# A change to a kernel

A Trainium2 kernel in Tile. Each change is traced through the code before it is run; then its result is given, and at the end why.

## The inputs

From the reference program:

~~~python
D_MODEL = 1024
BATCH = 1
SEQ = 2048
DEPTH = 1
GRID_W = 64
CTX_LEN = 256
HG_DIM = 128
HG_WIDTH = D_MODEL // 2
HG_HEADS = HG_WIDTH // HG_DIM
MLP_WIDTH = D_MODEL - HG_WIDTH
MLP_HEADS = 4
MLP_DIM = MLP_WIDTH // MLP_HEADS
MLP_CHUNK = 128
SCAN_CHUNK = 32
MIX_WIDTH = HG_WIDTH + MLP_WIDTH
PROJ_WIDTH = 5 * HG_WIDTH + 2 * MLP_WIDTH
D_FF = 2816
CONV_W = 3
EPS = 1e-6
kernel_name = "hybrid_hgrn2_gmlp_dit_prefix"
_drawn_inputs = setup_inputs
def setup_inputs(seed: int = 0) -> dict:
    key = jax.random.key(seed)
    ks = jax.random.split(key, 22)
    nrm = jax.random.normal
    L, D, F = DEPTH, D_MODEL, D_FF
    return {
        "x": nrm(ks[0], (BATCH, SEQ, D), jnp.float32),
        "c": nrm(ks[1], (BATCH, D), jnp.float32),
        "ctx": nrm(ks[2], (BATCH, CTX_LEN, D), jnp.float32),
        "c_ctx": nrm(ks[3], (D,), jnp.float32),
        "w_ada": nrm(ks[4], (L, D, 6 * D), jnp.float32) * (0.5 * D ** -0.5),
        "b_ada": nrm(ks[5], (L, 6 * D), jnp.float32) * 0.02,
        "norm_mix": 1.0 + 0.1 * nrm(ks[6], (L, D), jnp.float32),
        "norm_ffn": 1.0 + 0.1 * nrm(ks[7], (L, D), jnp.float32),
        "w_in": nrm(ks[8], (L, D, PROJ_WIDTH), jnp.float32) * D ** -0.5,
        "lb_logits_fwd": nrm(ks[9], (L, HG_WIDTH), jnp.float32),
        "lb_logits_bwd": nrm(ks[10], (L, HG_WIDTH), jnp.float32),
        "hg_norm": 1.0 + 0.1 * nrm(ks[11], (L, HG_WIDTH), jnp.float32),
        "sgu_norm_g": 1.0 + 0.1 * nrm(ks[12], (L, MLP_WIDTH), jnp.float32),
        "sgu_norm_b": 0.02 * nrm(ks[13], (L, MLP_WIDTH), jnp.float32),
        "w_spatial": nrm(ks[14], (L, MLP_HEADS, MLP_CHUNK, MLP_CHUNK), jnp.float32) * MLP_CHUNK ** -0.5,
        "b_spatial": 1.0 + 0.1 * nrm(ks[15], (L, MLP_HEADS, MLP_CHUNK), jnp.float32),
        "w_out": nrm(ks[16], (L, MIX_WIDTH, D), jnp.float32) * MIX_WIDTH ** -0.5,
        "w_up": nrm(ks[17], (L, D, 2 * F), jnp.float32) * D ** -0.5,
        "conv_w": nrm(ks[18], (L, CONV_W, CONV_W, F), jnp.float32) / CONV_W,
        "conv_b": 0.02 * nrm(ks[19], (L, F), jnp.float32),
        "w_down": nrm(ks[20], (L, F, D), jnp.float32) * F ** -0.5,
        "norm_final": 1.0 + 0.1 * nrm(ks[21], (D,), jnp.float32),
    }
def setup_inputs(seed=0):
    import zlib
    import numpy as np
    out = dict(_drawn_inputs(seed))
    spreads = {}
    factors = {'ctx': 200.0,
     'c_ctx': 123.725,
     'hg_norm': 3.737,
     'sgu_norm_g': 3.804,
     'sgu_norm_b': 25.181,
     'b_spatial': 3.641,
     'conv_b': 8.0}
    for name, (base, spread) in spreads.items():
        noise = np.random.default_rng([zlib.crc32(name.encode()), seed]).standard_normal(out[name].shape)
        drawn = base * np.exp(spread * noise) if base else spread * noise
        out[name] = __import__('jax').numpy.asarray(drawn.astype(out[name].dtype))
    for name, factor in factors.items():
        out[name] = (out[name] * factor).astype(out[name].dtype)
    return out
~~~

## The kernel

This version passes the check below. Parts that the changes do not touch are left out, as marked.

~~~python
from contextlib import ExitStack
import numpy as np
import concourse.bass as bass
from concourse import mybir
from concourse.masks import make_identity
from concourse._compat import with_exitstack
F32 = mybir.dt.float32
F32R = mybir.dt.float32r
BF16 = mybir.dt.bfloat16
U8 = mybir.dt.uint8
AF = mybir.ActivationFunctionType
ALU = mybir.AluOpType
PSUM = bass.MemoryType.PSUM
DRAM = bass.MemoryType.DRAM
P = 128
D = 1024
NK = D // P
SEQ = 2048
TH = SEQ // 2
NCH = TH // P
CTX = 256
HW = 512
NH = 4
FF = 2816
NF = FF // P
GW = 64
# ... lines 27 to 29 left out
SB = 32
NB_ = LV.index(SB)
AL = 512
# ... lines 33 to 36 left out
        same = (i[:, None] // (2 * b)) == (i[None, :] // (2 * b))
        opp = (i[:, None] // b) != (i[None, :] // b)
        m.append(same & opp)
    m.append(np.eye(P, dtype=bool))
    return np.ascontiguousarray(np.stack(m, 1).reshape(P, 8 * P).astype(np.float32))
def view(t, off, dims):
    return bass.AP(t.tensor, t.offset + off, [list(t.ap[0])] + [list(d) for d in dims])
# ... lines 44 to 46 left out
    def matmul(self, out, lhsT, rhs, **kw):
        n = 1
        for _, count in rhs.ap[1:]:
            n *= count
        if lhsT.ap[1][1] < P and out.ap[0][1] == lhsT.ap[1][1]:
            self.t += 2 * (n / 1200 + 0.016) / 4
        else:
            self.t += n / 2400 + 0.0135 if rhs.dtype == F32R else 2 * max(0.112, n / 1200 + 0.005)
        return self.engine.matmul(out, lhsT, rhs, **kw)
    def transpose(self, out, in_, identity):
        self.t += 0.109
        return self.engine.transpose(out, in_, identity)
@with_exitstack
def tile_trunk(ctx, tc, x, c, cx, c_ctx, w_ada, b_ada, norm_mix, norm_ffn, w_in, hg_norm, sgu_g, sgu_b,
               w_sp, b_sp, w_out, w_up, conv_w, conv_b, w_down, norm_final, masks, out):
    nc = tc.nc
    V, S, G, T = nc.vector, nc.scalar, nc.gpsimd, Tensor(nc.tensor)
    ld = nc.sync.dma_start
    st = nc.sync.dma_start
    pin = tc.keep_in_program_order
    x = x[0]
    w_ada, w_in, w_out, w_up, w_down = w_ada[0], w_in[0], w_out[0], w_up[0], w_down[0]
    cst = ctx.enter_context(tc.tile_pool(name="cst", bufs=1))
    dr = ctx.enter_context(tc.tile_pool(name="dr", bufs=1, space=DRAM))
    ident = cst.tile([P, P], F32, name="ident")
# ... lines 72 to 87 left out
    xl_d = dr.tile([P, NK, TH], F32, name="xl_d")
    wo_d = dr.tile([P, NK, 2, D], F32, name="wo_d")
# ... lines 90 to 98 stand in the diff
        keep(S.copy(hi, raw))
        (eng or G).tensor_sub(lo, raw, hi.bitcast(F32))
    def mm3(ps, lhi, llo, rhi, rlo, first, last):
        T.matmul(ps, lhi, rhi, start=first, stop=False)
        T.matmul(ps, lhi, rlo, start=False, stop=False)
        T.matmul(ps, llo, rhi, start=False, stop=last)
    class Pump:
        def __init__(self):
            self.tasks, self.soon, self.at = [], [], 0.0
        def add(self, g):
            self.tasks.append(g)
        def later(self, fn, wait):
            self.soon.append((T.t + wait, fn))
        def step(self):
            while self.tasks:
                try:
                    wait = next(self.tasks[0])
                except StopIteration:
                    self.tasks.pop(0)
                    continue
                self.at = T.t + wait
                return
        def slot(self):
            due = [fn for at, fn in self.soon if at <= T.t]
            self.soon = [e for e in self.soon if e[0] > T.t]
            for fn in due:
                fn()
            if self.tasks and T.t >= self.at:
                self.step()
        def drain(self):
            while self.tasks:
                self.step()
        def flush(self):
            while self.soon:
# ... lines 133 to 141 stand in the diff
        ps = es1.enter_context(tc.tile_pool(name="ps1", bufs=1, space=PSUM, reuse_waits="tile"))
        p1 = es1.enter_context(tc.tile_pool(name="p1", bufs=1, reuse_waits="tile"))
        pm = es1.enter_context(tc.tile_pool(name="pm", bufs=1, reuse_waits="tile"))
        pk = esk.enter_context(tc.tile_pool(name="pk", bufs=1, side="right", reuse_waits="tile"))
        ph = esh.enter_context(tc.tile_pool(name="ph", bufs=1, side="right", reuse_waits="tile"))
# ... lines 147 to 154 left out
            return ps.tile([P, 512], F32, tag=tag, name=tag, bufs={"pj": 3, "sc": 2, "mi": 3}[tag])
        raws, turn = {"w": [0, 1, 2], "b": [1, 2]}, {"w": 0, "b": 0}
        def raw_tile(use="b"):
            turn[use] += 1
            return p1.tile([P, D], F32, tag=f"raw{raws[use][(turn[use] - 1) % len(raws[use])]}", name="raw")
# ... lines 160 to 184 left out
        def put(dst, src, wait=2.5):
            hg_q.later(lambda: pin(st(dst, src)), wait)
        def x_sums():
            return pm.tile([P, 8], F32, tag="xss", name="xss", bufs=2)
        def x_square(xs, ss, i0=0, keep=pin):
# ... lines 190 to 192 left out
        def x_scale(xs, ss, keep=pin):
# ... lines 194 to 202 left out
        def x_mod(pt, k, hi, lo, n, eng):
            fl = pm.tile([P, 512], F32, tag="sig", name="xfl", bufs=2)
            modulate(fl[:, :n], pt, 0, k, eng)
            split(hi, lo, fl[:, :n], V)
# ... lines 207 to 216 left out
        acc = ph.tile([P, 2, 512], F32, tag="S", name="acc")
        cw = ph.tile([P, 8 * SB + 34], F32, tag="qs", name="cw")
        c32, sel, bcol, nb = cw[:, :8 * SB], cw[:, 8 * SB:8 * SB + 2], cw[:, 8 * SB + 2:8 * SB + 18], cw[:, 8 * SB + 18:8 * SB + 26]
        c32 = c32.rearrange("p (k w) -> p k w", w=SB)
        G.memset(c32, 0.0)
        def load_ada(g, qs=(0, 1)):
# ... lines 223 to 250 left out
        chl = pk.tile([P, NK, CTX], F32R, tag="F", name="ch", align_bytes=AL)
        cll = ph.tile([P, NK, CTX], F32R, tag="Q", name="cl", align_bytes=AL)
        def ctx_mods(k0):
            fls = [pm.tile([P, 512], F32, tag="sig", name="xfl", bufs=2) for i in range(2)]
            def part(i, n, eng):
                modulate(fls[i][:, n * CTX:(n + 1) * CTX], pct[k0 // 2 + i][:, n * CTX:(n + 1) * CTX], 1, k0 + 2 * i + n, eng)
# ... lines 257 to 264 left out
            part(1, 0, V)
            part(1, 1, S)
# ... lines 267 to 273 stand in the diff
            for i in range(2):
                ld(xc[i], cx[0][i * P:(i + 1) * P, :])
# ... lines 276 to 328 left out
        def x_first(g0, xs):
            for k in range(NK):
# ... lines 331 to 333 left out
                sl = slice(g0 * P, g0 * P + 512)
                x_mod(pt, k, xh[:, k, sl], xl[:, k, sl], 512, S if k % 2 else V)
                if k % 2:
# ... lines 337 to 344 stand in the diff
                for i in range(2 * q, 2 * q + 2):
                    pin(ld(xs[i], x_rows[4 + i]))
# ... lines 347 to 355 left out
            done.add("x0a")
# ... lines 357 to 365 stand in the diff
                    ld(xs[i], x_rows[NCH + g + i])
                yield 6.0
                ss = x_sums()
# ... lines 369 to 371 left out
                for k in range(0, NK, 2):
                    pt = bank("mi")
# ... lines 374 to 387 stand in the diff
            for i in range(0, P, SB):
                ld(mf[i:i + SB], masks.rearrange("p (l j) -> p l j", j=P)[i:i + SB, :NB_, i:i + SB])
            V.tensor_copy(msk, mf)
            yield 1.0
            wsr = pm.tile([P, NH, P], F32, tag="nt", name="wsr", bufs=2)
            ld(wsr, w_sp[0].rearrange("h p q -> p h q"))
            bsb = pm.tile([P, NH, P], F32, tag="nt", name="bsb", bufs=2)
# ... lines 395 to 404 left out
            for h in range(NH):
                V.scalar_tensor_tensor(out=rh[:, h, :], in0=pv[:, h * P:(h + 1) * P], scalar=sgb[:, h:h + 1],
                                       in1=bsb[:, h, :], op0=ALU.mult, op1=ALU.add)
            yield 0.0
# ... lines 409 to 415 stand in the diff
                T.transpose(pv[:, :99], tr, ident[:99, :99])
# ... lines 417 to 429 left out
            t2 = ph.tile([P, 2 * (W // (2 if od else 4))], F32, tag=f"T{int(od)}", name="tot")
# ... lines 431 to 433 left out
        def run_banks(banks, peek=None):
# ... lines 435 to 463 left out
        def tile_banks(col, sink, W=TH, pre=None):
            return [(col, n0, min(512, W), sink, pre if n0 == 0 else None) for n0 in range(0, W, 512)]
        def sink_gate(F, K, d_t, d_k):
            def f(n0, n, pj):
# ... lines 468 to 502 stand in the diff
                S.copy(vc[:, :n], pj)
                def g():
                    pt = bank("mi")
                    for i in range(n // P):
                        T.transpose(pt[:, i * P:(i + 1) * P], vc[:, i * P:(i + 1) * P], ident)
                    S.copy(vt[:, n0:n0 + n], pt[:, :n])
                hg_q.later(g, 2.2)
# ... lines 510 to 521 left out
            kt = ph.tile([P, 512], F32, tag="on", name="ckt", bufs=2)
# ... lines 523 to 536 left out
        def need(q, what):
            while what not in done:
                if hg_q.soon:
                    hg_q.flush()
                    continue
                assert q.tasks
                q.step()
        def marked(g, what):
            yield from g
            done.add(what)
        cS = ph.tile([P, 4, CTX], F32, tag="S", name="cS")
        cf = ph.tile([P, NCH + 1, P], F32, tag="fs", name="cf")
        cb = ph.tile([P, NCH + 1, P], F32, tag="bst", name="cb")
        sets = [(cS[:, 0:2, :], cS[:, 2:4, :], view(cb, 0, [[1, CTX]])),
                (view(cf, 0, [[CTX, 2], [1, CTX]]), view(cf, 2 * CTX, [[CTX, 2], [1, CTX]]), view(cb, CTX, [[1, CTX]]))]
# ... lines 552 to 572 left out
        sg_d = [dr.tile([P, TH], F32, name=f"sg{h}") for h in range(NH)]
        def sgu(hh, h):
# ... lines 575 to 584 left out
            def sv(n0, n, pj):
                gv = pm.tile([P, 512], F32, tag="vv", name="gv", bufs=2)
                S.activation(gv, pj, AF.Gelu)
                def ln():
# ... lines 589 to 592 left out
                    mv = pm.tile([P, 4, 2], F32, tag="mv", name="mv", bufs=2)
                    for i in range(4):
                        V.bn_stats(out=bs[:, i, :], in_=pt[:, i * P:(i + 1) * P])
                        V.bn_aggr(out=mv[:, i, :], in_=bs[:, i, :])
                    r = rstd(pm, mv[:, :, 1], 4, 1.0)
# ... lines 598 to 608 stand in the diff
                            T.matmul(pz[:, i * P:(i + 1) * P], nt[:, i * P:(i + 1) * P], wsT[:, h, :],
# ... lines 610 to 615 left out
                    hg_q.later(rows, 3.4)
                    hg_q.later(mix, 7.0)
# ... lines 618 to 632 stand in the diff
                        T.transpose(pt[:, i * P:(i + 1) * P], on[:, i * P:(i + 1) * P], ident)
                    ot = pm.tile([P, 512], F32, tag="ot", name="ot", bufs=2)
# ... lines 635 to 641 left out
        def chain(states, reverse, h0, tot):
# ... lines 643 to 648 left out
            else:
                S.copy(states[:, NCH, :], h0)
                for i in range(NCH - 1, -1, -1):
                    o = h0 if i == 0 else states[:, i, :]
# ... lines 653 to 661 stand in the diff
            yield 6.5
            near = ph.tile([P, NCH, SB], F32, tag="near", name="near")
            def scores(key, query, w, across, dims):
                pb = bank("sc")[:, :NCH * w].rearrange("p (c t) -> p c t", t=w)
                for c in range(NCH):
                    for i in range(0, P, SB):
                        t = i - i % w
                        if across:
                            t += w - 2 * (t % (2 * w))
                        off = c * P + t + (t // w % 2 * TH if across else 0)
                        T.matmul(pb[i:i + SB, c, :], key[:, c * P + i:c * P + i + SB], view(query, off, dims),
                                 start=True, stop=True, tile_position=(0, i))
                return pb
# ... lines 675 to 677 left out
            tot = F
# ... lines 679 to 717 stand in the diff
            for d, dst, o in ((0, fs, 1), (1, bs_, 0)):
                for g in range(0, NCH, 4):
# ... lines 720 to 729 stand in the diff
                chain(bs_, True, hb[h], lambda i: tot[:, 0, i:i + 1])
            else:
# ... lines 732 to 738 stand in the diff
                for i in range(4):
                    ch = g + i
                    sl = slice(ch * P, (ch + 1) * P)
# ... lines 742 to 748 left out
                else:
                    ot = pm.tile([P, 512], F32, tag="ot", name="op", bufs=2)
# ... lines 751 to 766 stand in the diff
                po = bank("mi")
# ... lines 768 to 770 left out
                sl = slice(g * P, g * P + 512)
# ... lines 772 to 784 stand in the diff
            def load(i):
# ... lines 786 to 800 left out
            for n, (e, k) in enumerate(todo):
# ... lines 802 to 806 left out
                load(n + 2)
# ... lines 808 to 814 stand in the diff
                if e in (0, 1, 6, 7):
                    T.matmul(pa[:1, :], ones[:, :1], acc, start=True, stop=True)
# ... lines 817 to 830 left out
        def w_down_ops():
# ... lines 832 to 840 left out
            for i, (j, cl) in enumerate(todo):
                if j == 0:
                    g = pm.tile([P, 512], F32, tag="acc", name="g2")
                    pin(ld(g, g_d[1:2, cl].broadcast_to([P, 512])))
# ... lines 845 to 855 stand in the diff
            def load(i):
# ... lines 857 to 878 left out
        def silu(dst, scale):
            def f(n0, n, pj):
                t = pm.tile([P, 512], F32, tag="sig", name="sig", bufs=2)
                S.activation(t, pj, AF.Sigmoid)
                V.scalar_tensor_tensor(out=dst[:, n0:n0 + n], in0=pj, scalar=scale, in1=t, op0=ALU.mult, op1=ALU.mult)
            return f
        def head(hh, h):
            prev = (hh, h - 1) if h else (hh - 1, NH - 1)
# ... lines 887 to 895 stand in the diff
                t["vt"] = ph.tile([P, TH], F32, tag="vt", name="vt", bufs=2)
            def pre_q():
                if prev[0] >= 0:
                    need(hg_q, (*prev, "diag"))
# ... lines 900 to 906 stand in the diff
                    bg_q.add(ada_blocks())
                    bg_q.add(conv_taps())
# ... lines 909 to 920 stand in the diff
        def sgu_banks(hh, h):
# ... lines 922 to 927 left out
        def with_post(banks, post):
            col, n0, n, sink, pre = banks[0]
            def both():
                post()
                if pre is not None:
                    pre()
            return [(col, n0, n, sink, both)] + banks[1:]
        made, posts = {}, {}
        def part(hh, name):
            h = int(name[1])
            if name[0] in "uv":
                if (hh, h, "s") not in made:
                    made[hh, h, "s"] = sgu_banks(hh, h)
                return made[hh, h, "s"][:2] if name[0] == "v" else made[hh, h, "s"][2:]
            if (hh, h) not in made:
                made[hh, h], posts[hh, h] = head(hh, h)
            return made[hh, h][name[0]]
# ... lines 945 to 952 stand in the diff
              (xa[1][0], 512, 512, xa[1][3], lambda: need(bg_q, "x0b"))]
        parts = {"c": ctx_banks, "g": xa, "v": part(0, "t0"), "q": part(0, "q0"), "s": part(0, "v0") + part(0, "u0"),
                 "t": part(0, "v1") + part(0, "u1")}
        seq = []
# ... lines 957 to 975 stand in the diff
            esh.close()
            pw = esw.enter_context(tc.tile_pool(name="pw", bufs=1, side="right", reuse_waits="tile"))
            first_o.append(lambda: pw.tile([P, 2, NK, P], F32R, tag="o", name="o", align_bytes=AL))
            early = len(wo)
# ... lines 980 to 987 stand in the diff
                first_o.append(o)
# ... lines 989 to 992 left out
        def wo_hook():
            if pre0 is not None:
                pre0()
            nxt[seq[-1][0], 512] = split_w((seq[-1][0], 512))
            open_wo()
        seq[i] = (*seq[i][:4], wo_hook)
        run_banks(seq)
        bg_q.drain()
        hg_q.flush()
    esx, esp = ExitStack(), ExitStack()
    pb = ctx.enter_context(tc.tile_pool(name="pb", bufs=1, reuse_waits="tile"))
    px = esx.enter_context(tc.tile_pool(name="px", bufs=1, reuse_waits="tile"))
# ... lines 1005 to 1011 left out
        return ps2.tile([P, 2, 512], F32, tag="dn", name="dn", bufs=2)
    def a_tiles():
        return tuple(px.tile([P, 4, P], F32R, tag=w, name=w, bufs=4, align_bytes=AL) for w in ("Ah", "Al"))
# ... lines 1015 to 1051 left out
    for hh in range(2):
# ... lines 1053 to 1057 left out
    prods = []
    first = [(0, 1, 2, 4, 8, 10, 12), (3, 5, 6, 7, 9, 11, 13)]
    for n, u in enumerate(units):
        at = first[n] if n < 2 else [14 * (n // 2) + 2 * i + 3 * (n % 2) for i in range(7)]
        prods += [(at[i], u, i) for i in range(7)]
    prods = [(u, i) for _, u, i in sorted(prods, key=lambda t: t[0])]
# ... lines 1064 to 1075 left out
    with tc.tile_pool(name="po", bufs=1, reuse_waits="tile") as po:
# ... lines 1077 to 1108 left out
        tiles = [(0, g) for g in range(NCH)] + [(1, g) for g in range(NCH)]
# ... lines 1110 to 1126 left out
        xs = []
        for t, (hh, g) in enumerate(tiles):
            if g % 2 == 0:
                ss = px.tile([P, 2], F32, tag="ss", name="ss", bufs=2)
# ... lines 1131 to 1138 left out
                units[1].load_half(0)
            pd = dbank()
# ... lines 1141 to 1148 stand in the diff
                    prep(n)
            xn = v_tile()[:, :D]
# ... lines 1151 to 1156 left out
            if g % 2:
                bg_q.drain()
# ... lines 1159 to 1166 left out
    as_d = [dr.tile([P, GW], F32, name=f"as{f}") for f in range(NF)]
    m_d = [dr.tile([P, SEQ], F32, name=f"m{f}") for f in range(NF)]
    pf = esx.enter_context(tc.tile_pool(name="pf", bufs=1, reuse_waits="tile"))
    B = [[xah[:, i] if i < NR else None, xal[:, i] if i < NR - 1 else None] for i in range(7)]
# ... lines 1171 to 1173 left out
        B[i][w] = yfar[:, n]
# ... lines 1175 to 1183 left out
    def g_rows(hh, f, n2):
        return view(gp[f % 4], (1 + 2 * n2) * RW + 1, [[4 * RW, 4], [RW, 2], [1, GW]])
# ... lines 1186 to 1192 stand in the diff
            ld(e[:, 0, :], gs_d[f][:, 1, :])
            ld(e[:, 1, :], as_d[f])
# ... lines 1195 to 1214 left out
        vt = v_tile()
# ... lines 1216 to 1224 left out
        vals[hh, f] = vt
# ... lines 1226 to 1236 left out
                return False
        return False
# ... lines 1239 to 1254 stand in the diff
        hh, f, kind = u.hh, u.f, u.kind
        if i == 0:
            t = pf.tile([P, 2 * 512], F32, tag="keep", name="keep", bufs=2)
# ... lines 1258 to 1266 left out
        c, n2, add = {1: (0, 0, u.u), 4: (1, 1, u.u3), 5: (0, 1, u.u3), 6: (1, 0, u.u)}[i]
# ... lines 1268 to 1298 left out
    def cast(n, a, b, at, bt):
        for (hi, lo), raw in ((at, a), (bt, b)):
            S.copy(hi, raw)
            pin(V.tensor_sub(lo, raw, hi.bitcast(F32)))
        ops[n] = *at, *bt
    def down(pd, n, i, first, last):
        mh, ml, wh, wl = ops[n]
        sl = slice(i * P, (i + 1) * P)
        mm3(pd, mh[:, sl], ml[:, sl], wh, wl, first, last)
    now = [0]
# ... lines 1309 to 1312 left out
    NP = len(prods)
    pos = {(units.index(u), i): n for n, (u, i) in enumerate(prods)}
    early = {}
# ... lines 1316 to 1322 left out
    for n, (u, i) in enumerate(prods):
        now[0] = n
# ... lines 1325 to 1332 left out
        if n == 11:
            bg_q.drain()
        if n == 12:
# ... lines 1336 to 1341 stand in the diff
                    load_b(1, j, w)
        prep(n + LOOK)
        if n == NP - 8:
            ts = [c_tile().rearrange("p a b -> p (a b)").bitcast(F32) for i in range(2)]
# ... lines 1346 to 1352 stand in the diff
            cast(j, early[j], wr[j], (mhl[:, j, 0, :], mhl[:, j, 1, :]),
# ... lines 1354 to 1363 stand in the diff
            down(pds[i], n, i, n == 0, False)
    esx.close()
    pd_ = ctx.enter_context(tc.tile_pool(name="pd", bufs=1, reuse_waits="tile"))
# ... lines 1367 to 1422 left out
        (a, b), (a2_, b2) = ra.pop(n), rb.pop(n, (None, None))
# ... lines 1424 to 1438 left out
    def square(t, ss, scale=1.0):
# ... lines 1440 to 1444 left out
        pin(V.scalar_tensor_tensor(out=t, in0=t, scalar=r, in1=nf, op0=ALU.mult, op1=ALU.mult))
# ... lines 1446 to 1456 left out
        o, ss = odd[i], odd_ss[i]
# ... lines 1458 to 1460 left out
        o, ss = odd[i], odd_ss[i]
# ... lines 1462 to 1468 left out
        pin(V.scalar_tensor_tensor(out=o[:, 0, :], in0=o[:, 0, :], scalar=r, in1=nf[:, :512], op0=ALU.mult, op1=ALU.mult))
# ... lines 1470 to 1477 left out
            def f():
                pin(V.tensor_add(e[:, 1, :], e[:, 1, :], o[:, 0, :]))
                pin(V.tensor_add(e[:, 1, :], e[:, 1, :], o[:, 1, :]))
            side.append(f)
        elif q == 4:
            def f():
                pin(V.tensor_add(o[:, 1, :], o[:, 1, :], o[:, 0, :]))
                xts[i] = get(mr(), xn_d[NCH + i])
                if i > 1:
                    odd_rows(i - 2)
# ... lines 1488 to 1491 left out
            def f():
                ss = pd_.tile([P, 2], F32, name=f"ess{i}")
                r = even_r[i] = ss[:, 1:2]
                square(flat(e), ss[:, 0:1])
                G.tensor_scalar(out=r, in0=ss[:, 0:1], scalar1=1.0 / D, scalar2=EPS, op0=ALU.mult, op1=ALU.add)
                G.tensor_tensor(out=r, in0=r, in1=mhalf[:, :1], op=ALU.pow)
                if i:
                    row_out(i - 1, flat(even[i - 1]), even_r[i - 1])
# ... lines 1500 to 1506 left out
        elif q in (1, 5):
            pin(V.tensor_add(e[:, q // 5, :], pd, e[:, q // 5, :]))
        elif q in (3, 4):
# ... lines 1510 to 1542 left out
        for _ in range(2 if q == 6 else 1):
# ... lines 1544 to 1568 left out
~~~

## The check

Each version is built for the chip and then run in the instruction-level simulator with its race detector on. The run must end, and the outputs must be finite and agree with the reference within bounds. A version can fail by a data race, a semaphore race, a deadlock, NaN or inf, wrong values, a read of memory that it has not written, or a refusal by the build. The simulator fills memory that was never written with NaN and refuses most reads of bytes that still belong to an earlier tile. Tile gives a tile its slot at its first write; tiles of one tag take their slots in the order in which the code first writes them, while other ready work may be reordered; a deadlock over slots is found when the kernel is built. The race detector takes semaphore waits and drains, with what follows from them, as order. Queue order serves between TensorE's matmuls and transposes, except in the row-tile case below; on another engine it does not order a compute instruction's write after an earlier compute instruction's read, whatever the distance. It also counts as data races, when nothing orders them, two engines on one PSUM bank and 32-partition quadrant, reads included; two matmuls from different row tiles of one tiling mode into one bank and quadrant; and two Pool instructions in which different Q7 cores both read or both write the same 16 partitions, the cores being counted from each operand's start partition. A wait on an engine's compute instruction covers its earlier compute instructions. Most reads of SBUF or PSUM bytes last written under another tensor's name are refused, padding included.

## Change 1, to the kernel above

~~~diff
--- before.py
+++ after.py
@@ -90,9 +90,9 @@
     wd_d = [dr.tile([P, 2, D], F32, name=f"wd{j}") for j in range(NF // 2)]
     xn_d = [dr.tile([P, D], F32, name=f"xn{i}") for i in range(2 * NCH)]
     def rstd(pool, ss, n, scale, bias=EPS, keep=lambda i: i):
-        r = pool.tile([P, 8], F32, tag="rs", name="rs")
+        r = pool.tile([P, 8], F32, tag="rs", name="rs", bufs=2)
         keep(G.tensor_scalar(out=r[:, :n], in0=ss, scalar1=scale, scalar2=bias, op0=ALU.mult, op1=ALU.add))
-        r2 = pool.tile([P, 8], F32, tag="rs2", name="rs2")
+        r2 = pool.tile([P, 8], F32, tag="rs2", name="rs2", bufs=4)
         G.tensor_tensor(out=r2[:, :n], in0=r[:, :n], in1=mhalf[:, :n], op=ALU.pow)
         return r2
     def split(hi, lo, raw, eng=None, keep=lambda i: i):
@@ -133,9 +133,10 @@
                 todo, self.soon = self.soon, []
                 for _, fn in todo:
                     fn()
-    hg_q, bg_q = Pump(), Pump()
+    hg_q, df_q, bg_q = Pump(), Pump(), Pump()
     def slot():
         hg_q.slot()
+        df_q.slot()
         bg_q.slot()
     es1, esh, esk, esw = ExitStack(), ExitStack(), ExitStack(), ExitStack()
     with es1:
@@ -267,7 +268,10 @@
             lo(0)
             hi(1)
             lo(1)
-        xg = [ph.tile([P, D], F32, tag=t, name="xg", bufs=2) for t in ("vt", "vt", "sgt", "sgt")]
+        def key_tile(tag, shape=(P, TH), dtype=F32, name="K"):
+            return pk.tile(list(shape), dtype, tag=tag, name=name, bufs=3 if tag == "M" else 2, align_bytes=AL)
+        xg = [ph.tile([P, D], F32, tag="vt", name="xg", bufs=2) for i in range(2)]
+        xg += [ph.tile([P, D], F32, tag="sgt", name="xg"), key_tile("R", name="xg")]
         x_rows = [x[i * P:(i + 1) * P, :] for i in range(2 * NCH)]
         with tc.manual_schedule():
             load_ada(2)
@@ -337,8 +341,7 @@
                     yield 1.6
         done = set()
         def x_start():
-            xk = [pk.tile([P, 2, D], F32, tag="K", name="xk", bufs=2, align_bytes=AL) for i in range(2)]
-            xs = [xk[i // 2][:, i % 2, :] for i in range(4)]
+            xs = [key_tile(t, name="xk") for t in "MMMR"]
             ss, ss2 = x_sums(), x_sums()
             for q in range(2):
                 x_square(xg[2 * q:2 * q + 2], ss, 2 * q)
@@ -357,9 +360,8 @@
             yield 3.0
             yield from x_first(4, xs)
         def x_second():
-            xk = pk.tile([P, 2, D], F32, tag="K", name="xk2", bufs=2, align_bytes=AL)
-            sp = pk.tile([P, 4, 512], F32R, tag="K", name="sp", bufs=2, align_bytes=AL)
-            xs = [xk[:, 0, :], xk[:, 1, :]]
+            xs = [key_tile("M", name="xk2") for i in range(2)]
+            sps = [key_tile(t, (P, 2, 512), F32R, "sp") for t in "MR"]
             n = 0
             for g in range(0, NCH, 2):
                 for i in range(2):
@@ -374,14 +376,14 @@
                     for kk in range(2):
                         for i in range(2):
                             o = kk * 256 + i * P
-                            pin(T.transpose(pt[:, o:o + P], xk[:, i, (k + kk) * P:(k + kk + 1) * P], ident))
-                    b = 2 * (n % 2)
+                            pin(T.transpose(pt[:, o:o + P], xs[i][:, (k + kk) * P:(k + kk + 1) * P], ident))
+                    sp = sps[n % 2]
                     n += 1
                     for kk in range(2):
                         sl = slice(kk * 256, kk * 256 + 256)
-                        x_mod(pt[:, sl], k + kk, sp[:, b, sl], sp[:, b + 1, sl], 256, S)
+                        x_mod(pt[:, sl], k + kk, sp[:, 0, sl], sp[:, 1, sl], 256, S)
                     for t, d in ((0, xh_d), (1, xl_d)):
-                        st(d[:, k:k + 2, g * P:g * P + 256], sp[:, b + t, :].bitcast(F32).rearrange("p (k c) -> p k c", k=2))
+                        st(d[:, k:k + 2, g * P:g * P + 256], sp[:, t, :].bitcast(F32).rearrange("p (k c) -> p k c", k=2))
                     yield 2.2
         def misc():
             mf = pm.tile([P, NB_, SB], F32, tag="gu", name="mf", bufs=2)
@@ -409,7 +411,7 @@
         def conv_taps():
             cw = conv_w[0].rearrange("a b (f p) -> (a b f) p", p=P)
             for i in range(2):
-                tr = pm.tile([99, P], F32, tag="nt", name="tr", bufs=2)
+                tr = raw_tile()[:99, :P]
                 ld(tr, cw[i * 99:(i + 1) * 99, :])
                 yield 5.0
                 pv = bank("mi")
@@ -468,35 +470,29 @@
                 S.activation(F[:, d_t, n0:n0 + n], pj, AF.Sigmoid)
                 S.activation(K[:, d_k, n0:n0 + n], pj, AF.Sigmoid, scale=-1.0)
             return f
-        def sink_gate_x(F, K, d_t, d_k):
+        def sink_gate_x(F, KS, d):
             def f(n0, n, pj):
-                S.activation(F[:, d_t, n0:n0 + n], pj, AF.Sigmoid)
-                if d_k == 0:
-                    o = view(K, n0, [[2, n // 2], [TH + 1, 2]])
-                else:
-                    o = view(K, n0 + TH, [[2, n // 2], [1 - TH, 2]])
-                S.activation(o, pj.rearrange("p (m h) -> p m h", h=2), AF.Sigmoid, scale=-1.0)
+                S.activation(F[:, 1 - d, n0:n0 + n], pj, AF.Sigmoid)
+                for h in range(2):
+                    S.activation(view(KS[(d + h) % 2], n0 + h, [[2, n // 2]]), view(pj, h, [[2, n // 2]]), AF.Sigmoid,
+                                 scale=-1.0)
             return f
-        def level_keys(K, B, tot):
-            W, nb = TH, TH // B
-            K2 = pk.tile([P, 2, W], F32, tag="K", name="K2", bufs=2, align_bytes=AL)
+        def level_keys(M, R, B, tot):
+            nb = TH // B
+            M2 = key_tile("M")
             if B == P // 2:
-                n = W // (2 * B)
-                src = [[2 * B, n], [B, 2], [1, B]]
-                t = view(tot, nb + 1, [[2, n], [-(nb + 1), 2], [0, B]])
-                V.tensor_mul(view(K2, 0, [[2 * B, n], [W + B, 2], [1, B]]), view(K, 0, src), t)
-                S.copy(view(K2, W, [[2 * B, n], [B - W, 2], [1, B]]), view(K, W, src))
-                return K2
-            n = W // (4 * B)
-            for a in range(2):
-                src = [[4 * B, n], [B, 2], [1, B]]
-                t = view(tot, nb + 1 + 2 * a, [[4, n], [-(nb + 1), 2], [0, B]])
-                keep = pin if B == 1 else lambda i: i
-                V.tensor_mul(view(K2, a * (2 * B + W), [[4 * B, n], [W + B - 2 * a * W, 2], [1, B]]),
-                             view(K, a * 2 * B, src), t)
-                keep(S.copy(view(K2, a * 2 * B + (1 - a) * W, [[4 * B, n], [B - W + 2 * a * W, 2], [1, B]]),
-                           view(K, W + a * 2 * B, src)))
-            return K2
+                n = TH // (2 * B)
+                keep_, over = (0, [[2 * B, n], [1, B]]), (B, [[2 * B, n], [1, B]])
+                S.copy(view(M2, *over), view(R, *over))
+                for dst, at, o in ((M2, keep_, nb + 1), (R, over, 0)):
+                    V.tensor_mul(view(dst, *at), view(M, *at), view(tot, o, [[2, n], [0, B]]))
+                return M2
+            n = TH // (4 * B)
+            pin(S.copy(view(M2, B, [[4 * B, n], [1, 2 * B]]), view(R, B, [[4 * B, n], [1, 2 * B]])))
+            for dst, off, step, o, o2 in ((M2, 0, 3 * B, nb + 1, 1 - nb), (R, B, B, 0, nb + 3)):
+                at = (off, [[4 * B, n], [step, 2], [1, B]])
+                V.tensor_mul(view(dst, *at), view(M, *at), view(tot, o, [[4, n], [o2, 2], [0, B]]))
+            return M2
         def sink_v(vt):
             def f(n0, n, pj):
                 vc = pm.tile([P, 512], F32, tag="vv", name="vv", bufs=2)
@@ -598,11 +594,10 @@
                     nt = pm.tile([P, 512], F32, tag="nt", name="nt", bufs=2)
                     def rows():
                         nm = pm.tile([P, 4], F32, tag="nm", name="nm", bufs=2)
-                        pin(V.scalar_tensor_tensor(out=nm, in0=mv[:, :, 0], scalar=-1.0, in1=r[:, :4], op0=ALU.mult,
-                                                   op1=ALU.mult))
+                        V.scalar_tensor_tensor(out=nm, in0=mv[:, :, 0], scalar=-1.0, in1=r[:, :4], op0=ALU.mult, op1=ALU.mult)
                         for i in range(4):
-                            pin(S.activation(nt[:, i * P:(i + 1) * P], pt[:, i * P:(i + 1) * P], AF.Identity,
-                                             bias=nm[:, i:i + 1], scale=r[:, i:i + 1]))
+                            S.activation(nt[:, i * P:(i + 1) * P], pt[:, i * P:(i + 1) * P], AF.Identity,
+                                         bias=nm[:, i:i + 1], scale=r[:, i:i + 1])
                     def mix():
                         pz = bank("mi")
                         for i in range(4):
@@ -618,15 +613,15 @@
                 hg_q.later(ln, 4.6)
             return su, sv
         def o_out(hh, h, g0, o, sg, what):
-            ss = ph.tile([P, 4], F32, tag="oss", name="oss", bufs=2)
+            ss = ph.tile([P, 4], F32, tag="oss", name="oss", bufs=4)
             for i in range(4):
                 jk = ph.tile([P, P], BF16, tag="ojk", name="ojk", bufs=2)
                 S.activation(jk, o[:, i * P:(i + 1) * P], AF.Square, accum_out=ss[:, i:i + 1])
             r = rstd(ph, ss, 4, 1.0 / P)
             def scaled():
                 on = ph.tile([P, 512], F32, tag="on", name="on", bufs=2)
-                pin(V.tensor_mul(on.rearrange("p (c q) -> p c q", q=P), o.rearrange("p (c q) -> p c q", q=P),
-                                 view(r, 0, [[1, 4], [0, P]])))
+                V.tensor_mul(on.rearrange("p (c q) -> p c q", q=P), o.rearrange("p (c q) -> p c q", q=P),
+                             view(r, 0, [[1, 4], [0, P]]))
                 def gated():
                     pt = bank("mi")
                     for i in range(4):
@@ -653,9 +648,9 @@
                     V.scalar_tensor_tensor(out=o, in0=states[:, i + 1, :], scalar=tot(i), in1=states[:, i, :],
                                            op0=ALU.mult, op1=ALU.add)
         def hg(hh, h, its):
-            F, K, qs = its["F"], its["K"], its["qs"]
+            F, (M, R), qs = its["F"], its["K"], its["qs"]
             kd = ph.tile([P, TH], F32, tag="T1", name="kd")
-            V.tensor_add(kd, K[:, 0, :], K[:, 1, :])
+            V.tensor_add(kd, M, R)
             Q = ph.tile([P, 2, TH], F32, tag="Q", name="Q", align_bytes=AL)
             for d in range(2):
                 V.tensor_mul(Q[:, d, :], qs, F[:, d, :])
@@ -679,39 +674,42 @@
             sc = None
             for l, B in enumerate(LV):
                 if B == SB:
+                    if hh and h:
+                        need(df_q, (0, h - 1, "gated"))
                     sc = ph.tile([P, NCH, P], F32, tag="S", name="sc")
                 if B < SB:
                     dims = [[2 * B, SB // (2 * B)], [TH + B, 2], [1, B]]
                     dims = dims[:2] if B == 1 else dims[SB == 2 * B:]
-                    pb = scores(K[:, 0, :], Q, SB, False, dims)
+                    pb = scores(M, Q, SB, False, dims)
                     V.copy_predicated(near, view(msk, l * SB, [[0, NCH], [1, SB]]), pb)
                 else:
-                    pb = scores(K[:, 0, :], Q, B, True, [[1, B]])
+                    pb = scores(M, Q, B, True, [[1, B]])
                     for i in range(0, P, B):
                         t = i + B - 2 * (i % (2 * B))
                         S.copy(sc[i:i + B, :, t:t + B], pb[i:i + B])
                         if B == SB:
                             S.copy(sc[i:i + B, :, i:i + B], near[i:i + B])
                 level_update(Q, TH, B, tot, False)
-                K = level_keys(K, B, tot)
+                M = level_keys(M, R, B, tot)
                 tot = next_tot(tot, TH, B)
+                if l == 0:
+                    done.add((hh, h, "first"))
                 yield 6.5 if l == 0 else 5.0
             if (hh, h) == (1, NH - 1):
                 wo_early("F")
-            kt = pk.tile([P, 2, TH], F32, tag="K", name="kt", bufs=2, align_bytes=AL)
-            for d in range(2):
+            kt = []
+            for K in (M, R):
+                kt.append(key_tile("M", name="kt"))
                 for g in range(0, TH, 512):
                     pt = bank("mi")
                     for i in range(4):
                         o = g + i * P
-                        T.transpose(pt[:, i * P:(i + 1) * P], K[:, d, o:o + P], ident)
-                    S.copy(kt[:, d, g:g + 512], pt)
+                        T.transpose(pt[:, i * P:(i + 1) * P], K[:, o:o + P], ident)
+                    S.copy(kt[-1][:, g:g + 512], pt)
             if (hh, h) == (1, NH - 1):
-                wo_early("K")
+                wo_early("MR")
             done.add((hh, h, "keys"))
             yield 2.5
-            if hh and h and (0, h - 1, "gated") not in done:
-                hg_q.flush()
             vt = its["vt"]
             fs = ph.tile([P, NCH + 1, P], F32, tag="fs", name="fs")
             bs_ = ph.tile([P, NCH + 1, P], F32, tag="bst", name="bs_")
@@ -720,10 +718,8 @@
                     pd = bank("mi")
                     for i in range(4):
                         sl = slice((g + i) * P, (g + i + 1) * P)
-                        T.matmul(pd[:, i * P:(i + 1) * P], kt[:, d, sl], vt[:, sl], start=True, stop=True)
+                        T.matmul(pd[:, i * P:(i + 1) * P], kt[d][:, sl], vt[:, sl], start=True, stop=True)
                     S.copy(dst[:, o + g:o + g + 4, :], pd.rearrange("p (c t) -> p c t", t=P))
-            if (hh, h) == (1, NH - 1):
-                wo_early("K")
             yield 1.0
             chain(fs, False, hf[h], lambda i: tot[:, 1, i:i + 1])
             if hh == 1:
@@ -732,7 +728,6 @@
                 S.copy(tb0[h], tot[:, 0, :])
                 put(dh_d[h], bs_[:, :NCH, :].rearrange("p c t -> p (c t)"), 1.4)
                 put(qb_d[h], Q[:, 0, :], 1.4)
-                put(sg_d[h], its["sgt"], 1.4)
             yield 7.0 if hh == 1 else 4.0
             for g in range(0, NCH, 4):
                 po = bank("mi")
@@ -751,16 +746,17 @@
                     S.copy(ot, po)
                     put(op_d[h][:, g * P:g * P + 512], ot, 2.0)
                 yield 1.0
-            if hh == 0:
-                return
-            Qb = ph.tile([P, 2, TH], F32, tag="Q", name="Qb", align_bytes=AL)[:, 0, :]
+            if hh:
+                df_q.add(deferred(h))
+        def deferred(h):
+            Qb = key_tile("M", name="Qb")
             op = ph.tile([P, TH], F32, tag="S", name="op")
             bs2 = ph.tile([P, NCH + 1, P], F32, tag="bst", name="bs2")
             sg = ph.tile([P, NCH + 1, P], F32, tag="fs", name="sg0")[:, :NCH, :].rearrange("p c t -> p (c t)")
             for dst, src in ((bs2[:, :NCH, :], dh_d[h].rearrange("p (c t) -> p c t", t=P)), (Qb, qb_d[h]), (op, op_d[h]),
                              (sg, sg_d[h])):
                 pin(ld(dst, src))
-            yield 5.0
+            yield 6.0
             chain(bs2, True, hb[h], lambda i: tb0[h][:, i:i + 1])
             yield 4.0
             for g in range(0, NCH, 4):
@@ -772,13 +768,20 @@
                 V.tensor_add(op[:, sl], po, op[:, sl])
                 o_out(0, h, g * P, op[:, sl], lambda: sg, (0, h, "gated"))
                 yield 1.0
+            while (0, h, "gated") not in done:
+                yield 2.0
         wo = []
-        def wo_load(t):
+        def wo_load(*pair):
             need(bg_q, "wo")
-            ld(t.bitcast(F32), wo_d[:, len(wo)])
-            wo.append(t)
-        def wo_early(tag):
-            wo_load(pk.tile([P, 2, D], F32R, tag=tag, name="wo", bufs=2 if tag == "K" else 1, align_bytes=AL))
+            for i, t in enumerate(pair):
+                ld(t.bitcast(F32), wo_d[:, len(wo), i])
+            wo.append(pair)
+        def wo_early(tags):
+            if tags == "F":
+                t = pk.tile([P, 2, D], F32R, tag="F", name="wo", align_bytes=AL)
+                wo_load(t[:, 0, :], t[:, 1, :])
+            else:
+                wo_load(*[key_tile(t, dtype=F32R, name="wo") for t in tags])
         def ada_blocks():
             todo = [(e, k) for e in range(8) for k in range(0, 8, 2)]
             wts, accs = [], []
@@ -808,7 +811,7 @@
                 if k < 6:
                     yield 1.4
                     continue
-                yield 0.6
+                yield 1.6
                 accs.pop()
                 pa = bank("mi")
                 hf_ = e % 2
@@ -845,11 +848,11 @@
                     yield 4.0
                 raw = raw_.pop(0)
                 pin(V.tensor_mul(raw, raw, view(g, 0, [[0, 2], [1, 512]])))
-                yield 4.0
+                yield 3.4
                 pin(st(wd_d[j][:, :, cl], raw))
-                yield 4.0
+                yield 3.4
                 load(i + 2)
-                yield 2.0
+                yield 1.8
         def w_out_ops():
             todo = [(k, slice(n * 512, n * 512 + 512)) for n in range(2) for k in range(NK)]
             raw_, g = [], None
@@ -887,9 +890,11 @@
             before = (hh, h - 2) if h > 1 else (hh - 1, NH - 2 + h)
             t = {}
             def pre_s():
-                if before[0] >= 0:
-                    need(hg_q, (*before, "gated" if before[0] else "end"))
-                t["sgt"] = ph.tile([P, TH], F32, tag="sgt", name="sgt", bufs=2)
+                if hh and h:
+                    need(hg_q, (*prev, "gated"))
+                elif prev[0] >= 0:
+                    need(hg_q, (*prev, "sgt"))
+                t["sgt"] = ph.tile([P, TH], F32, tag="sgt", name="sgt")
             def pre_v():
                 if before[0] >= 0:
                     need(hg_q, (*before, "end"))
@@ -900,7 +905,7 @@
                 t["qs"] = ph.tile([P, TH], F32, tag="qs", name="qs")
             def pre_g():
                 if prev[0] >= 0:
-                    need(hg_q, (*prev, "keys"))
+                    need(hg_q, (*prev, "first"))
                 else:
                     need(bg_q, "x1")
                     raws["w"] = [0]
@@ -909,12 +914,22 @@
                     bg_q.add(w_down_ops())
                     bg_q.add(marked(w_out_ops(), "wo"))
                 t["F"] = pk.tile([P, 2, TH], F32, tag="F", name="F", align_bytes=AL)
-                t["K"] = pk.tile([P, 2, TH], F32, tag="K", name="K", bufs=2, align_bytes=AL)
+                t["K"] = [key_tile("M"), key_tile("R")]
             def post():
                 hg_q.add(marked(hg(hh, h, t), (hh, h, "end")))
-            ff = tile_banks(0 * HW + h * P, lambda: sink_gate_x(t["F"], t["K"], 1, 0), TH, pre_g)
-            fb = tile_banks(1 * HW + h * P, lambda: sink_gate_x(t["F"], t["K"], 0, 1))
-            return {"g": tile_banks(4 * HW + h * P, lambda: silu(t["sgt"], 1.0), TH, pre_s),
+            ff = tile_banks(0 * HW + h * P, lambda: sink_gate_x(t["F"], t["K"], 0), TH, pre_g)
+            fb = tile_banks(1 * HW + h * P, lambda: sink_gate_x(t["F"], t["K"], 1))
+            def sink_g():
+                f = silu(t["sgt"], 1.0)
+                def g(n0, n, pj):
+                    f(n0, n, pj)
+                    if hh == 0 and n0:
+                        def keep_():
+                            pin(st(sg_d[h], t["sgt"]))
+                            done.add((0, h, "sgt"))
+                        hg_q.later(keep_, 2.5)
+                return g
+            return {"g": tile_banks(4 * HW + h * P, sink_g, TH, pre_s),
                     "t": tile_banks(2 * HW + h * P, lambda: sink_v(t["vt"]), TH, pre_v),
                     "q": tile_banks(3 * HW + h * P, lambda: silu(t["qs"], float(P) ** -0.5), TH, pre_q),
                     "b": [ff[0], fb[0], ff[1], fb[1]]}, post
@@ -945,8 +960,10 @@
         def sequence(hh, names, post):
             out_ = []
             for name in names.split():
-                out_ += with_post(part(hh, name), post)
-                post = posts[hh, int(name[1])] if name[0] == "b" else lambda: None
+                two = [part(hh, n) for n in name.split("+")]
+                out_ += with_post([b_ for pair in zip(*two) for b_ in pair], post)
+                last = name == "q0" if name[1] == "0" and hh else name[0] == "b"
+                post = posts[hh, int(name[1])] if last else lambda: None
             return out_, post
         xa = part(0, "g0")
         xa = [(xa[0][0], 0, 512, xa[0][3], lambda p=xa[0][4]: (need(bg_q, "x0a"), p())),
@@ -957,19 +974,19 @@
         for item in "c c c c c c g c g v c v q c q s c s s c s t c t t t".split():
             seq.append(parts[item].pop(0))
         assert not any(parts.values())
-        rest, post = sequence(0, "b0 g1 t1 q1 v2 b1 g2 t2 q2 u2 b2 g3 t3 q3 v3 b3 u3", ctx_last)
+        rest, post = sequence(0, "b0 g1 t1 q1 b1 g2 t2 q2 b2 g3 t3 q3 v2 b3 u2 v3+u3", ctx_last)
         seq += rest
-        run_banks(seq, 3 * HW)
+        run_banks(seq, 0)
         for q in range(0, TH, 512):
             for k in range(0, NK, 2):
                 ld(xh[:, k:k + 2, q:q + 512].bitcast(F32), xh_d[:, k:k + 2, q:q + 512])
                 ld(xl[:, k:k + 2, q:q + 512].bitcast(F32), xl_d[:, k:k + 2, q:q + 512])
-        seq, post = sequence(1, "q0 t0 b0 g0 t1 q1 b1 g1 t2 q2 v0 b2 g2 t3 q3 u0 b3 g3 v1 u1 v2 u2 v3 u3", post)
+        seq, post = sequence(1, "b0 q0 t0 g0 q1 b1 t1 v0 g1 q2 b2 t2 u0 g2 q3 b3 t3 v1 g3 u1 v2 u2 v3 u3", post)
         first_o = []
         def open_wo():
-            while hg_q.tasks:
+            while hg_q.tasks or df_q.tasks:
                 hg_q.flush()
-                hg_q.step()
+                (hg_q if hg_q.tasks else df_q).step()
             hg_q.flush()
             bg_q.drain()
             hg_q.flush()
@@ -980,8 +997,10 @@
             def load():
                 raw = raw_tile().rearrange("p (k c) -> p k c", c=P)
                 ld(raw, oT_d[0][:, :, 0:P])
-                for k in range(early, NK):
-                    wo_load(pw.tile([P, 2, D], F32R, name=f"wo{k}", align_bytes=AL))
+                wo_early("MM")
+                for k in range(early + 1, NK):
+                    t = pw.tile([P, 1 if k == early + 1 else 2, D], F32R, name=f"wo{k}", align_bytes=AL)
+                    wo_load(t[:, 0, :], key_tile("R", dtype=F32R, name="wo") if k == early + 1 else t[:, 1, :])
                 yield 17.0
                 o = first_o[0]()
                 split(o[:, 0], o[:, 1], raw, V, pin)
@@ -1141,8 +1160,8 @@
             o = ops.pop(t)
             for n in range(2):
                 for k in range(NK):
-                    mm3(pd[:, n, :], o[:, 0, k, :], o[:, 1, k, :], wo[k][:, 0, n * 512:(n + 1) * 512],
-                        wo[k][:, 1, n * 512:(n + 1) * 512], k == 0, k == NK - 1)
+                    mm3(pd[:, n, :], o[:, 0, k, :], o[:, 1, k, :], wo[k][0][:, n * 512:(n + 1) * 512],
+                        wo[k][1][:, n * 512:(n + 1) * 512], k == 0, k == NK - 1)
                     bg_q.slot()
             if t + 1 == nt_:
                 for n in range(3):
@@ -1186,7 +1205,7 @@
     def v_cols(hh, f, n2):
         return view(vals[hh, f], hh * GW + n2 * P, [[2 * P, 4], [1, P]])
     vals, work, tapped = {}, [], set()
-    out_v, back = [0], []
+    out_v, back, stores = [0], [], []
     def edge(hh, f):
         e = edges[:, f % 4]
         if hh:
@@ -1239,16 +1258,22 @@
     def need(which, key):
         while key not in which:
             if not conv_step():
+                if not back:
+                    put_stores(len(prods))
                 back.pop(0)
                 out_v[0] -= 1
     def put_m(hh, f):
-        vt = vals[hh, f]
-        if hh == 0:
-            st(m_d[f][:, :TH - GW], vt[:, :TH - GW])
-            st(as_d[f], vt[:, TH - GW:TH])
-        else:
-            st(m_d[f][:, TH - GW:], vt)
-        back.append(now[0] + 6)
+        stores.append((now[0] + 3, hh, f))
+    def put_stores(n):
+        while stores and stores[0][0] <= n:
+            _, hh, f = stores.pop(0)
+            vt = vals[hh, f]
+            if hh == 0:
+                pin(st(m_d[f][:, :TH - GW], vt[:, :TH - GW]))
+                pin(st(as_d[f], vt[:, TH - GW:TH]))
+            else:
+                pin(st(m_d[f][:, TH - GW:], vt))
+            back.append(now[0] + 4)
     def quad(p, kind):
         return p.rearrange("p (j c) -> p j c", c=P) if kind == "a" else p.rearrange("p (j r c) -> p j r c", r=2, c=GW)
     def after(u, i, p):
@@ -1336,6 +1361,7 @@
             edges = px.tile([P, 7, P], F32R, tag="yst", name="edges", bufs=2, align_bytes=AL).bitcast(F32)
             edges = edges[:, :4, :].rearrange("p f (w c) -> p f w c", w=2)
         after(u, i, p)
+        put_stores(n)
         for j in range(7):
             if last_use[j] == n - 4:
                 for w in range(2):
@@ -1346,7 +1372,7 @@
             wr = [ts[j // 2][:, j % 2 * 512:j % 2 * 512 + 512] for j in range(3)]
             for j in range(3):
                 ld(wr[j], b_src(0, 0, j))
-        if n in (NP - 4, NP - 3, NP - 2):
+        if n in (NP - 4, NP - 3):
             j = n - NP + 4
             if j == 0:
                 mhl = pb.tile([P, 3, 2, TH], F32R, tag="xal", name="mhl", align_bytes=AL)
@@ -1354,10 +1380,13 @@
                  [t.rearrange("p a b -> p (a b)") for t in a_tiles()])
         conv_step() and conv_step()
     assert not work
+    cast(2, early[2], wr[2], (mhl[:, 2, 0, :], mhl[:, 2, 1, :]), [t.rearrange("p a b -> p (a b)") for t in a_tiles()])
+    put_stores(NP + 3)
     esp.close()
     ps3 = ctx.enter_context(tc.tile_pool(name="ps3", bufs=1, space=PSUM, reuse_waits="tile"))
     def banks():
-        return [ps3.tile([P, 512], F32, tag="dn", name="dn", bufs=8) for i in range(NCH)]
+        t = [ps3.tile([P, 512], F32, tag="dn", name="dn", bufs=8) for i in range(NCH)]
+        return t[4:] + t[:4]
     pds = banks()
     for n in range(3):
         for i in range(NCH):
~~~

### Trace

1. Hunks in order.
- `rstd`: `rs` gets 2 slots, `rs2` 4.
- New pump `df_q`.
- `key_tile`: pool `pk`, tag M (3 slots), tag R (2 slots), 4 KiB each; `xg[2]` on `sgt` (now 1 slot), `xg[3]` on R.
- `x_start`: tiles M, M, M, R. `x_second`: `xs` M, M; `sps` M, R.
- `conv_taps`: `tr` moves from `nt` to a raw tile.
- `sink_gate_x`, `level_keys`: K splits into M and R; R is updated in place.
- `rows`, `scaled`: pins removed; `oss` 4 slots.
- `hg`: `kt` is two M tiles; the tail becomes `deferred(h)`, `Qb` on M.
- `wo_load`/`wo_early`: pairs of tiles.
- Yield times change.
- `pre_s`, `pre_g`, `sink_g`: new marks "first" and "sgt"; the `sg_d` store moves.
- `sequence`: new bank orders, peek 0.
- `open_wo`, out-projection: `wo[k][0]`, `wo[k][1]`.
- FFN: `m_d`/`as_d` stores delayed and pinned; `cast(2)` after the loop; `banks()` rotated.

2. Does `sink_gate_x` keep the layout? The old `ff` call had `d_t=1, d_k=0`: even columns to K[0], odd to K[1]. New `d=0` writes `F[:, 1]`, h=0 to `KS[0]` at `n0`, h=1 to `KS[1]` at `n0+1`. The old `fb` sent even columns to K[1] and odd to K[0] through step `1 - TH`; new `d=1` gives `KS[1]` for h=0 and `KS[0]` for h=1. Four banks fill M and R fully. Both PSUM reads are ScalarE, so no second engine joins the bank.

3. Does `level_keys` match for B < 64? Per group of four blocks, the old code gave: M0 = M0·tot[nb+1], R1 = M1·tot[0], R2 = M2·tot[nb+3], M3 = M3·tot[2], M1 = R1, M2 = R2, R0 and R3 unchanged. New first tuple: offset 0, step 3B, tot offsets nb+1 and nb+1+(1−nb) = 2. Second tuple: blocks 1 and 2, offsets 0 and nb+3. The copy fills M2 columns B..3B from R. At B=1: n=256, nb=1024, highest tot index 1027+1020 = 2047, inside F's 2048. At B=32: n=8, nb=32, highest 35+28 = 63 of 64. Values agree.

4. At B=64, n=8: `over` is block 1; M2 block 1 = R block 1, M2 block 0 = M·tot[17], R block 1 = M block 1·tot[0], as in the old strides. The in-place write is the new hazard: `S.copy(view(M2...), view(R...))` reads R before `V.tensor_mul(view(R...))` overwrites the same columns. Both views carry R's tensor, the copy is written first, and Tile places a wait for that write-after-read.

5. M and R slots at the start. R: `xg[3]`, then `xs[3]`, two of two. M: three `xs`. `x_second` takes M, M, M and R after `x_first(4, xs)` has read those. The first `pre_g` runs `need(bg_q, "x1")` before `key_tile("M"), key_tile("R")`; the line marking "x1" is left out.

6. M slots inside a head. After "first", the next head's M may be live: current M, M2 and next M make 3. Each further M2 needs the M two back, whose last readers (`scores`, the two multiplies) are written earlier. `kt[0]` sits beside the final M and next M; `kt[1]` needs the final M, read by the transposes just written. F has one slot: its last printed readers are in level 0, where `tot = F`, ahead of the mark.

7. Can `Qb` make a fourth live M? `deferred(0)` starts when `hg(1,0)` ends; M(1,1), its M2 and `Qb` make 3. M(1,2) is first written in the first sink of `b2`. In the worst case `q2`'s `need(hg_q, (*prev, "diag"))` forces head 0 to end only there. By the `Tensor` clock a bank of 24 matmuls costs 24 × 0.227 = 5.4; two `q2` banks and one `b2` bank give about 16, while `Qb`'s last matmuls come after yields 6 + 4 + 1 = 11. `Qb` is finished in code order first, so the pinned copy has its slot.

8. Tags S, fs, bst. `deferred(h-1)` holds `op`, `sg0`, `bs2`; `need(df_q, (0, h - 1, "gated"))` stands before `sc`, and `fs`, `bs_` come later still. `assert q.tasks` holds, since `deferred` is queued at the end of the previous `hg` and loops until the mark. This replaces the removed `hg_q.flush()` block.

9. `sgt` with one slot. For hh=0 the second sink (`n0` = 512) queues `pin(st(sg_d[h], t["sgt"]))` after both halves are written; `pre_s` of the next head needs that mark, and (1,0) needs (0,3,"sgt"). For hh=1, `g1` needs (1,0,"gated"), and `hg(1,0)` was posted at `t0`. `xg[2]` precedes the first `sgt`, guarded by "x0a". `sg_d[h]` is stored long before `deferred` loads it.

10. Sequence. For hh=1, `b0` gives `last` false and `q0` true, so `hg(1,0)` starts with F, K and `qs` written. `its["vt"]` is read after yields of about 49 clock units from the post; `t1` takes 11 and `g1` ends six banks (32) after it. `"v3+u3"` has `name[0]` = "v", no post; its zip alternates columns as the `b` list does. Peek 0 equals the column of `ff[0]` for h=0. How `run_banks` tests `peek`, the body of `sgu` and the index of `wo_hook` are left out.

11. `wo` count: "F" is k=0, "MR" k=1, so `early` = 2; "MM" is k=2, k=3 is one `pw` half plus R, k=4..7 full `pw` tiles: 8 pairs, each loaded from `wo_d[:, len(wo), i]`. In head (1,3) no next M exists: `kt[0]`, `kt[1]`, wo-M make 3; `Qb` follows the `kt` matmuls; "MM" follows the drain of `df_q`. R holds wo-R and, after R(1,3) is transposed, the k=3 half. The loads bitcast to F32, so no DMA cast arises.

12. Space: `pk` 24 to 28 KiB, `ph` loses 4 KiB of `sgt`, `pw` 40 to 36 KiB; the `rs`, `rs2`, `oss` growth is a few hundred bytes. The total cannot be formed.

13. `tr`: 99 × 128 of raw1 or raw2, loaded, then transposed over the same range; `bg_q` runs its tasks in turn.

14. FFN stores. `back` is now filled only after the store is written, and `need` calls `put_stores(len(prods))` when `back` is empty, so a `vt` slot is counted free only behind its reader. `as_d[f]` is stored three trips late, while `edge(1, f)` belongs to the other half. The last entry has due time at most NP−1+3, which `put_stores(NP + 3)` covers before `esx.close()`. `cast(2)` precedes its `down`. The rotated `pds` are eight separate banks, each started with `n == 0`. The placing of the `early` loads is left out.

15. No fault follows from the printed lines. The riskiest new access is the in-place write of R after ScalarE's read, closed by the copy standing first on the same tile. The nearest residual risk is a slot cycle on M through the pinned copy, closed by step 7's count and `need(df_q, ...)`. The version is expected to pass.

Verdict before the run: it passes the check (chance of passing: 66 in 100).

### Result

The version passed the check. It also gave the right result on a Trainium2 chip.

## Why change 1 passed

A near version deadlocked:

~~~text
DeadlockException: Deadlock detected!
Tile raw_4683 (needed by I-4684, InstDMACopy from kernel.py::164) is waiting for a slot of tag 'raw0' of pool 'p1' (bufs=1); all of that tag's slots are held by raw_4442.
Tile tr_4520 (needed by I-4521, InstDMACopy from kernel.py::415) is waiting for a slot of tag 'nt' of pool 'pm' (bufs=2); all of that tag's slots are held by nt_4332, nt_4441.
Tile Q_4717 (needed by I-4719, InstTensorTensor from kernel.py::659) is waiting for a slot of tag 'Q' (without tag= or offset=, a tile's tag is its name) of pool 'ph' (bufs=1); all of that tag's slots are held by Q_3834.
[cut]
~~~

From that version to this one:

~~~diff
--- before.py
+++ after.py
@@ -412,5 +412,5 @@
             cw = conv_w[0].rearrange("a b (f p) -> (a b f) p", p=P)
             for i in range(2):
-                tr = pm.tile([99, P], F32, tag="nt", name="tr", bufs=2)
+                tr = raw_tile()[:99, :P]
                 ld(tr, cw[i * 99:(i + 1) * 99, :])
                 yield 5.0
@@ -537,11 +537,8 @@
                     continue
                 assert q.tasks
-                print('%8.1f forced'%T.t, what)
                 q.step()
         def marked(g, what):
-            print('%8.1f start'%T.t, what)
             yield from g
             done.add(what)
-            print('%8.1f end'%T.t, what)
         cS = ph.tile([P, 4, CTX], F32, tag="S", name="cS")
         cf = ph.tile([P, NCH + 1, P], F32, tag="fs", name="cf")
@@ -852,9 +849,9 @@
                 raw = raw_.pop(0)
                 pin(V.tensor_mul(raw, raw, view(g, 0, [[0, 2], [1, 512]])))
-                yield 4.0
+                yield 3.4
                 pin(st(wd_d[j][:, :, cl], raw))
-                yield 4.0
+                yield 3.4
                 load(i + 2)
-                yield 2.0
+                yield 1.8
         def w_out_ops():
             todo = [(k, slice(n * 512, n * 512 + 512)) for n in range(2) for k in range(NK)]
@@ -1020,5 +1017,4 @@
         seq[i] = (*seq[i][:4], wo_hook)
         run_banks(seq)
-        print('%8.1f phase end'%T.t)
         bg_q.drain()
         hg_q.flush()
~~~

The weakest place was slot sharing between pumps. The rule comes from the check: a tile takes its slot at its first write, in code order within a tag, and a cycle over slots stops the build.

`nt` has `bufs=2`. Each `sgu` tile `nt` is written in `rows` and read by the matmuls of `mix`, queued with `hg_q.later(mix, 7.0)` and needing `bank("mi")`. In the near version `conv_taps`, stepped by `bg_q`, took `tr` from that tag. The message shows `tr_4520` waiting while `nt_4332, nt_4441` hold both slots. The closing edge is cut. The waits on `raw0` and `Q` are likely downstream of it.

`tr = raw_tile()[:99, :P]` removes this wait. The default use "b" gives `raw1` or `raw2`, `raws["w"] = [0]` is set before `conv_taps` is queued, and `bg_q` runs one task at a time. So `tr` waits on no printed `sgu` tile. The same diff also drops prints and shortens yields in `w_down_ops`, a task that `bg_q` runs after `conv_taps`; the new tag was not run alone.

The earlier passing kernel also had `tr` on `nt`. It was likely protected by the older bank order; restoring it was not run.

The trace in hindsight. The forecast was right. Steps 3 and 4 (values of `level_keys`, the in-place write of R) and steps 6 to 8 (slots of M, then of S, `fs` and `bst`) carried it, and their numbers recount correctly. Step 7's worst case is set too late: `g1` stands before `q2` in the sequence and, as step 9 says, already needs (1,0,"gated"), so the margin for `Qb` is larger than the 16 against 11 given there.

Step 13 checked the range, the tag and the queue of `tr`, and missed that leaving `nt` avoids a deadlock. Step 15 ranked M as the nearest slot risk, and the pins removed from `rows` and `scaled` were only listed, in step 1. Step 2's "Both PSUM reads" is false: each call of `f` makes three reads of `pj`, all on ScalarE.

Steps 5, 10 and 14 rested on left-out lines, step 7 on a clock estimate, and step 12 formed no total. Its 40 and 36 KiB for `pw` count the `wo` tiles alone; the tile `o` in that pool adds 8 KiB to both. The pass settles the slots, the space and `peek`.

To carry over. When a change reorders Tile work that is emitted by several pumps, list for each small-`bufs` tag shared across pumps who holds the slots at every first write. Then check whether the holders' last readers need a slot that the waiting tile's own consumer takes first.
